# A change to a kernel

A Trainium2 kernel in Tile for eight cores. Each change is traced through the code before it is run; then its result is given, and at the end why.

## The inputs

From the reference program:

~~~python
D_MODEL = 1024
BATCH = 1
SEQ = 256
DEPTH = 1
MEM_LEN = 256
ATT_HEADS = 8
ATT_HEAD_DIM = 64
ATT_WIDTH = ATT_HEADS * ATT_HEAD_DIM
MOBA_BLOCK = 256
MOBA_TOPK = 3
QUERY_CHUNK = 32
REL_BUCKETS = 32
REL_MAX_DIST = 128
CONV_WIDTH = D_MODEL // 2
CONV_K = 3
XATT_HEADS = 4
XATT_HEAD_DIM = 128
XATT_WIDTH = XATT_HEADS * XATT_HEAD_DIM
N_BRANCH = 3
N_EXPERTS = 32
TOP_K = 4
D_EXPERT = D_MODEL
SWIGLU_LIMIT = 7.0
SWIGLU_ALPHA = 1.702
ROUTE_BLOCK = 128
EPS = 1e-5
NEG = -1e30
IN_COLS = 3 * ATT_WIDTH + 3 * CONV_WIDTH + XATT_WIDTH + N_BRANCH * D_MODEL
kernel_name = "hybrid_moba_shortconv_xattn_moe"
_drawn_inputs = setup_float32
def setup_float32(seed: int = 0) -> dict:
    key = jax.random.key(0)
    ks = jax.random.split(key, 24)
    f32 = jnp.float32
    L = DEPTH
    def nrm(k, shape, fan_in):
        return jax.random.normal(k, shape, f32) * (fan_in ** -0.5)
    def gain(k, shape):
        return 1.0 + 0.05 * jax.random.normal(k, shape, f32)
    return {
        "x": jax.random.normal(ks[0], (BATCH, SEQ, D_MODEL), f32),
        "mem": jax.random.normal(ks[1], (BATCH, MEM_LEN, D_MODEL), f32),
        "rel_bias": 0.3 * jax.random.normal(ks[2], (REL_BUCKETS, ATT_HEADS), f32),
        "norm_mix_g": gain(ks[3], (L, D_MODEL)),
        "w_in": nrm(ks[4], (L, D_MODEL, IN_COLS), D_MODEL),
        "b_gate": 0.1 * jax.random.normal(ks[5], (L, N_BRANCH, D_MODEL), f32),
        "conv_w": nrm(ks[6], (L, CONV_K, CONV_WIDTH), CONV_K),
        "norm_mem_g": gain(ks[7], (L, D_MODEL)),
        "w_mem_kv": nrm(ks[8], (L, D_MODEL, 2 * XATT_WIDTH), D_MODEL),
        "w_br_att": nrm(ks[9], (L, ATT_WIDTH, D_MODEL), ATT_WIDTH),
        "w_br_conv": nrm(ks[10], (L, CONV_WIDTH, D_MODEL), CONV_WIDTH),
        "w_br_xatt": nrm(ks[11], (L, XATT_WIDTH, D_MODEL), XATT_WIDTH),
        "w_out": nrm(ks[12], (L, D_MODEL, D_MODEL), D_MODEL),
        "norm_ffn_g": gain(ks[13], (L, D_MODEL)),
        "w_router": nrm(ks[14], (L, D_MODEL, N_EXPERTS), D_MODEL),
        "b_router": 0.01 * jax.random.normal(ks[15], (L, N_EXPERTS), f32),
        "w_gu": nrm(ks[16], (L, N_EXPERTS, D_MODEL, 2 * D_EXPERT), D_MODEL),
        "b_gu": 0.01 * jax.random.normal(ks[17], (L, N_EXPERTS, 2 * D_EXPERT), f32),
        "w_down": nrm(ks[18], (L, N_EXPERTS, D_EXPERT, D_MODEL), D_EXPERT),
        "b_down": 0.01 * jax.random.normal(ks[19], (L, N_EXPERTS, D_MODEL), f32),
        "norm_final_g": gain(ks[20], (D_MODEL,)),
    }
def setup_float32(seed=0):
    import zlib
    import numpy as np
    out = dict(_drawn_inputs(seed))
    spreads = {}
    factors = {'norm_mem_g': 3.748, 'b_router': 3.136, 'b_gu': 8.0, 'b_down': 8.0}
    for name, (base, spread) in spreads.items():
        noise = np.random.default_rng([zlib.crc32(name.encode()), seed]).standard_normal(out[name].shape)
        drawn = base * np.exp(spread * noise) if base else spread * noise
        out[name] = __import__('jax').numpy.asarray(drawn.astype(out[name].dtype))
    for name, factor in factors.items():
        out[name] = (out[name] * factor).astype(out[name].dtype)
    return out
def setup_inputs():
    return {k: jnp.asarray(v).astype(jnp.bfloat16) for k, v in setup_float32(0).items()}
~~~

## The kernel

This version passes the check below.

~~~python
import math
from contextlib import ExitStack
import ml_dtypes
import numpy as np
import concourse.bass as bass
from concourse import mybir
BF = mybir.dt.bfloat16
F32 = mybir.dt.float32
AF = mybir.ActivationFunctionType
ALU = mybir.AluOpType
AX = mybir.AxisListType
CORES = ("core_a", "core_b", "hbm")
GROUP = [list(range(8))]
D = 1024
EPS = 1e-5
NEG = -1e30
C = 64
RLEN = 384
BULK_DEPTH = 3
def input_shard_spec():
    return {
        "rel_bias": (None, CORES),
        "b_gate": (None, None, CORES),
        "conv_w": (None, None, CORES),
        "w_br_att": (None, None, CORES),
        "w_br_conv": (None, None, CORES),
        "w_br_xatt": (None, None, CORES),
        "w_out": (None, CORES, None),
        "w_gu": (None, CORES, None, None),
        "b_gu": (None, CORES, None),
        "w_down": (None, CORES, None, None),
        "b_down": (None, CORES, None),
    }
def t5_bucket(n):
    if n < 16:
        return n
    large = 16 + int(np.float32(np.log(np.float32(n / 16)) / np.float32(math.log(8.0))) * np.float32(16))
    return min(large, 31)
def constants():
    c = np.zeros((128, 640), np.float32)
    c[:, 0:128] = np.eye(128)
    c[:, 128:256] = np.eye(128)[::-1]
    c[:, 256:384] = np.triu(np.ones((128, 128)), 1)
    i = np.arange(128)
    c[:, 384:512] = (i[:, None] % 32) == (i[None, :] % 32)
    for t in range(2):
        c[i, 512 + 32 * t + 16 * t + i % 16] = 1.0
    c[:, 576:640] = np.arange(1, 65)[None, :]
    onehot = np.zeros((33, RLEN + 256), np.float32)
    for k in range(RLEN):
        d = 255 - k
        onehot[t5_bucket(d) if d >= 0 else 32, k] = 1.0
    for j in range(4):
        onehot[j, RLEN + 32 * j:RLEN + 32 * j + 32] = 1.0
        onehot[4 + j, RLEN + 128 + 32 * j:RLEN + 128 + 32 * j + 32] = 1.0
    return c.astype(ml_dtypes.bfloat16), onehot.astype(ml_dtypes.bfloat16)
def kernel(tc, ins, outs):
    nc = tc.nc
    out = outs[0]
    pid = nc.partition_id()
    cnp, ohnp = constants()
    const_d = nc.inline_tensor(cnp, name="const_tab")
    onehot_d = nc.inline_tensor(ohnp, name="onehot_tab")
    scr = nc.dram_tensor("bias_scr", [1, RLEN], BF)
    x, mem = ins["x"], ins["mem"]
    w_in, w_kv = ins["w_in"], ins["w_mem_kv"]
    with (
        tc.sbuf_pool(name="keep", bufs=1) as sp,
        tc.sbuf_pool(name="wring", bufs=13) as wp,
        tc.psum_pool(name="ps", bufs=7) as pp,
        tc.psum_pool(name="pfin", bufs=1) as pf_pool,
    ):
        phase = ExitStack()
        mp = phase.enter_context(tc.sbuf_pool(name="mix", bufs=1))
        class tp:
            @staticmethod
            def tile(shape, dt, *, name, tag, bufs=2):
                return cur[0].tile(shape, dt, name=name, tag=tag, bufs=bufs)
        cur = [mp]
        def ps(shape, dt=F32):
            return pp.tile(shape, dt, name="ps", tag="ps")
        y_src = mp.tile([128, 512], BF, name="y_src")
        y_all = sp.tile([128, 8, 512], BF, name="y_all")
        p_src = mp.tile([128, 2, 2, D], BF, name="p_src")
        p_all = sp.tile([128, 2, 2, D], BF, name="p_all")
        h_src = sp.tile([128, 256], BF, name="h_src")
        h_all = sp.tile([128, 8, 256], BF, name="h_all")
        r_src = sp.tile([32, 32], F32, name="r_src")
        r_all = sp.tile([128, 2, 32], F32, name="r_all")
        m_all = [sp.tile([128, 2, 256], BF, name=f"m_all{c}") for c in range(4)]
        f_src = sp.tile([128, 256], BF, name="f_src")
        f_all = sp.tile([128, 8, 256], BF, name="f_all")
        def ring(name):
            return wp.tile([128, 4096], BF, name=name, tag="w")
        rX, rA, rG, rB = (ring(n) for n in ("rX", "rA", "rG", "rB"))
        rH = mp.tile([128, 2, 8, 512], BF, name="rH")
        mt = rX[:, 0:2048].rearrange("p (t d) -> p t d", t=2)
        xt = rX[:, 2048:4096].rearrange("p (t d) -> p t d", t=2)
        rowA = mp.tile([16, 128], BF, name="rowA")
        rowB = mp.tile([96, 128], BF, name="rowB")
        mhalf = sp.tile([128, 2], F32, name="mhalf")
        nc.gpsimd.memset(mhalf[:], -0.5)
        tab = mp.tile([33, 1], BF, name="tab")
        nc.gpsimd.memset(tab[:], NEG)
        nc.gpsimd.memset(rowB[:], 0.0)
        nc.scalar.dma_start(out=rowA[8:16, :], in_=ins["norm_mem_g"][0].rearrange("(k p) -> k p", p=128))
        nc.scalar.dma_start(out=rowA[0:8, :], in_=ins["norm_mix_g"][0].rearrange("(k p) -> k p", p=128))
        oh = sp.tile([33, RLEN + 256], BF, name="oh")
        onehot, blk = oh[:, 0:RLEN], oh[0:8, RLEN:RLEN + 256]
        nc.gpsimd.dma_start(out=oh[:], in_=onehot_d[:, :])
        nc.gpsimd.dma_start(out=tab[0:32, :], in_=ins["rel_bias"][:, :])
        nc.sync.dma_start(out=mt, in_=mem[0].rearrange("(t p) d -> p t d", p=128))
        cst = sp.tile([128, 640], BF, name="cst")
        nc.sync.dma_start(out=cst[:], in_=const_d[:, :])
        nc.sync.dma_start(out=xt, in_=x[0].rearrange("(t p) d -> p t d", p=128))
        wB = rB[:, 0:1024].rearrange("p (k c) -> p k c", k=8)
        wX = rB[:, 1024:2048].rearrange("p (k c) -> p k c", k=8)
        wO = rB[:, 2048:3072]
        nc.sync.dma_start(out=wO, in_=ins["w_out"][0])
        nc.sync.dma_start(out=wB[0:64], in_=ins["w_br_att"][0].rearrange("(p k) c -> p k c", p=64))
        nc.sync.dma_start(out=wB[64:128], in_=ins["w_br_conv"][0].rearrange("(p k) c -> p k c", p=64))
        wK = rG[:, 3072:4096].rearrange("p (k c) -> p k c", k=8)
        nc.sync.dma_start(out=wK, in_=w_kv[0, :, bass.ds((pid >> 1) * 128, 128)].rearrange("(k p) c -> p k c", p=128))
        wQ = rA[:, 3072:4096].rearrange("p (k c) -> p k c", k=8)
        nc.sync.dma_start(out=wQ, in_=w_in[0, :, bass.ds((pid >> 1) * 128 + 3072, 128)].rearrange("(k p) c -> p k c", p=128))
        wV = rB[:, 3072:3584].rearrange("p (k c) -> p k c", k=8)
        nc.sync.dma_start(out=wV, in_=w_kv[0, :, bass.ds(pid * 64 + 512, 64)].rearrange("(k p) c -> p k c", p=128))
        wA = rA[:, 0:3072].rearrange("p (k s c) -> p k s c", k=8, s=6)
        for s in (0, 1, 2, 4, 5, 3):
            nc.sync.dma_start(
                out=wA[:, :, 2 * (s % 3) + s // 3, :],
                in_=w_in[0, :, bass.ds(pid * 64 + 512 * s, 64)].rearrange("(k p) c -> p k c", p=128),
            )
        wG = rG[:, 0:3072].rearrange("p (k b c) -> p k b c", k=8, b=3)
        for b in range(3):
            nc.sync.dma_start(
                out=wG[:, :, b, :],
                in_=w_in[0, :, bass.ds(pid * 128 + 3584 + 1024 * b, 128)].rearrange("(k p) c -> p k c", p=128),
            )
        nc.sync.dma_start(out=wX[0:64], in_=ins["w_br_xatt"][0].rearrange("(p k) c -> p k c", p=64))
        nc.sync.dma_start(out=wX[64:128], in_=ins["w_br_xatt"][0].rearrange("(p k) c -> p k c", p=64))
        xo = sp.tile([32, D], BF, name="xo")
        gains = sp.tile([8, 256], BF, name="gains")
        wR = sp.tile([128, 8, 32], BF, name="wR")
        bR = sp.tile([1, 32], BF, name="bR")
        bD = sp.tile([4, D], BF, name="bD")
        def late_loads(after):
            def load(dst, src):
                i = nc.gpsimd.dma_start(out=dst, in_=src)
                tc.add_manual_dep(
                    i.ins, after.ins.name,
                    mybir.DependencyInfo(mybir.DependencyClass.NoSync, mybir.DependencyReason.DATA),
                    reason="later than the norms",
                )
            load(rowB[0:3, :], ins["b_gate"][0])
            load(rowB[3:6, 64:128], ins["conv_w"][0])
            load(rowB[32:96, :], ins["b_gu"][0].rearrange("e (f p) -> (e f) p", p=128))
            load(scr[:, :], rrow[:])
            load(hank[:], bass.AP(scr, 0, [[1, 128], [1, 256]]))
            load(wR[:], ins["w_router"][0].rearrange("(k p) c -> p k c", p=128))
            load(bR[:], ins["b_router"][0:1, :])
            for t in range(2):
                load(xo[16 * t:16 * t + 16, :], x[0, bass.ds(pid * 16 + 128 * t, 16), :])
            load(gains[0:4, :], ins["norm_ffn_g"][0].rearrange("(j c) -> j c", j=4))
            load(gains[4:8, :], ins["norm_final_g"].rearrange("(j c) -> j c", j=4))
            load(bD[:], ins["b_down"][0])
        bulk = []
        def stream(dst, src):
            i = nc.sync.dma_start(out=dst, in_=src)
            if len(bulk) >= BULK_DEPTH:
                tc.add_manual_dep(
                    i.ins,
                    bulk[-BULK_DEPTH].ins.name,
                    mybir.DependencyInfo(mybir.DependencyClass.Sync, mybir.DependencyReason.DATA),
                    reason="bounded depth",
                )
            bulk.append(i)
        gu_w = {}
        for e in range(4):
            wge = ins["w_gu"][0, e].rearrange("(k p) f -> p k f", p=128)
            for u in range(2):
                for s in range(2):
                    t_ = wp.tile([128, 8, 512], BF, name="wt", tag="w")
                    for hk in range(2):
                        stream(t_[:, 4 * hk:4 * hk + 4, :], wge[:, 4 * hk:4 * hk + 4, 1024 * s + 512 * u:1024 * s + 512 * u + 512])
                    gu_w[e, u, s] = t_
        dn_w = {}
        for c in range(4):
            for q in range(2):
                t_ = wp.tile([128, 2, 8, 256], BF, name="wt", tag="w")
                for e in range(2):
                    wde = ins["w_down"][0, 2 * q + e].rearrange("(k p) f -> p k f", p=128)
                    for hk in range(2 if (c, q, e) == (3, 1, 1) else 1):
                        ks = slice(4 * hk, 4 * hk + 4) if (c, q, e) == (3, 1, 1) else slice(0, 8)
                        stream(t_[:, e, ks], wde[:, ks, 256 * c:256 * c + 256])
                dn_w[c, q] = t_
        ident, anti, upper = cst[:, 0:128], cst[:, 128:256], cst[:, 256:384]
        sel = [cst[:, 512:544], cst[:, 544:576]]
        iota1 = cst[:, 576:640]
        ident_f = sp.tile([128, 128], F32, name="ident_f")
        group_f = sp.tile([128, 128], F32, name="group_f")
        gcols = sp.tile([128, 16], F32, name="gcols")
        rrow = mp.tile([1, RLEN], BF, name="rrow")
        ones = sp.tile([128, 128], BF, name="ones")
        nc.gpsimd.memset(ones[:], 1.0)
        hank = mp.tile([128, 256], BF, name="hank")
        gF = sp.tile([128, 256], F32, name="gF")
        gL = sp.tile([128, 256], F32, name="gL")
        def spread_gains():
            for i, g in enumerate((gF, gL)):
                pgn = ps([128, 256])
                nc.tensor.matmul(pgn[:], lhsT=blk[:, 128 * i:128 * i + 128], rhs=gains[:], start=True, stop=True)
                nc.scalar.activation(g[:], pgn[:], AF.Copy)
        def rstd_of(ss, shape, tag):
            v = tp.tile(shape, F32, name="rv_" + tag, tag="rv_" + tag)
            nc.vector.tensor_scalar(v[:], ss, 1.0 / D, EPS, ALU.mult, ALU.add)
            r = tp.tile(shape, F32, name="rr_" + tag, tag="rr_" + tag)
            pows.append(nc.gpsimd.tensor_tensor(r[:], v[:], mhalf[:, 0:shape[1]], ALU.pow))
            return r
        pows = []
        def norm_stats(src, tag):
            ss = mp.tile([128, 2], F32, name=tag + "ss")
            nc.scalar.activation(p_src[:, 0, 0], src[:, 0, :], AF.Square, accum_out=ss[:, 0:1])
            nc.vector.scalar_tensor_tensor(p_src[:, 1, 0], src[:, 1, :], 1.0, src[:, 1, :], ALU.mult, ALU.mult, accum_out=ss[:, 1:2])
            return rstd_of(ss[:], [128, 2], tag)
        def norm_diag(r, tag):
            dg = mp.tile([128, 2, 2, 128], BF, name=tag + "dg")
            for t in range(2):
                nc.vector.tensor_scalar(dg[:, t, 0, :], ident_f[:], r[:, t:t + 1], None, ALU.mult)
            for t in range(2):
                nc.vector.scalar_tensor_tensor(dg[:, t, 1, :], ident_f[:], r[:, t:t + 1], dg[:, t, 0, :], ALU.mult, ALU.subtract)
            return dg
        def norm_T(src, dg, gcol, hT, ks):
            for k in ks:
                p_ = ps([128, 256])
                for t in range(2):
                    for h in range(2):
                        nc.tensor.matmul(
                            p_[:, 128 * t:128 * t + 128], lhsT=src[:, t, 128 * k:128 * k + 128], rhs=dg[:, t, h, :],
                            start=h == 0, stop=h == 1,
                        )
                nc.scalar.activation(hT[:, k, 0:256], p_[:], AF.Copy, scale=gcol[:, k:k + 1])
                nc.vector.scalar_tensor_tensor(hT[:, k, 256:512], p_[:], gcol[:, k:k + 1], hT[:, k, 0:256], ALU.mult, ALU.subtract)
        with tc.collective(
            replica_groups=GROUP,
            shared_outs=[y_all[:], p_all[:], h_all[:], r_all[:], f_all[:]] + [m[:] for m in m_all],
            sems=9,
        ) as cc:
            sem_y, sem_p, sem_h, sem_r, sem_f = cc.sems[0:5]
            sem_m = cc.sems[5:9]
            E = mybir.EngineType
            mT, hT = rH[:, 1], rH[:, 0]
            with tc.manual_schedule(engines={E.PE, E.DVE, E.Activation, E.Pool}):
                rm = norm_stats(mt, "m")
                nc.vector.tensor_copy(ident_f[:], ident)
                dgm = norm_diag(rm, "m")
                ptr = ps([128, 16], BF)
                nc.tensor.transpose(ptr[:], rowA[:], ident[0:16, 0:16])
                nc.vector.tensor_copy(gcols[:], ptr[:])
                rx = norm_stats(xt, "x")
                norm_T(mt, dgm, gcols[:, 8:16], mT, range(0, 3))
                dgx = norm_diag(rx, "x")
                norm_T(mt, dgm, gcols[:, 8:16], mT, range(3, 8))
                norm_T(xt, dgx, gcols[:, 0:8], hT, range(8))
                pr = ps([1, RLEN])
                nc.tensor.matmul(pr[:], lhsT=tab[:], rhs=onehot, start=True, stop=True)
                nc.vector.tensor_copy(rrow[:], pr[:])
                late_loads(pows[1])
            nc.vector.tensor_copy(group_f[:], cst[:, 384:512])
            def project(dst, w, act, lo=True):
                n = 2 if lo else 1
                for k in range(8):
                    for h in range(n):
                        nc.tensor.matmul(dst, lhsT=w(k), rhs=act[:, k, 256 * h:256 * h + 256], start=k + h == 0, stop=k == 7 and h == n - 1)
            def split(dst, src, rows=slice(0, 128), scale=None):
                nc.scalar.activation(dst[rows, 0], src, AF.Copy)
                nc.vector.tensor_tensor(dst[rows, 1], src, dst[rows, 0], ALU.subtract)
            def softmax_rows(p_, n, scale, out, lo):
                m = tp.tile([128, 1], F32, name="sm", tag="sm")
                nc.vector.tensor_reduce(m[:], p_[:, 0:n], AX.X, ALU.max)
                nm = tp.tile([128, 1], F32, name="snm", tag="snm")
                nc.vector.tensor_scalar(nm[:], m[:], -scale, None, ALU.mult)
                e = tp.tile([128, 256], F32, name="se", tag="se")
                s_ = tp.tile([128, 1], F32, name="ssum", tag="ssum")
                nc.scalar.activation(e[:, 0:n], p_[:, 0:n], AF.Exp, bias=nm[:], scale=scale, accum_out=s_[:])
                ri = tp.tile([128, 1], F32, name="sri", tag="sri")
                nc.vector.reciprocal(ri[:], s_[:])
                nc.vector.tensor_scalar(out[:, 0, 0:n], e[:, 0:n], ri[:], None, ALU.mult)
                if lo:
                    nc.vector.scalar_tensor_tensor(out[:, 1, 0:n], e[:, 0:n], ri[:], out[:, 0, 0:n], ALU.mult, ALU.subtract)
            pk = ps([128, 256])
            project(pk[:], lambda k: wK[:, k, :], mT)
            xk = mp.tile([128, 2, 256], BF, name="xk")
            split(xk, pk[:])
            pq = ps([128, 256])
            project(pq[:], lambda k: wQ[:, k, :], hT)
            xq = mp.tile([128, 2, 256], BF, name="xq")
            split(xq, pq[:])
            pxv = ps([128, 2, 64])
            for t in range(2):
                for k in range(8):
                    for h in range(2):
                        o = 256 * h + 128 * t
                        nc.tensor.matmul(pxv[:, t, :], lhsT=mT[:, k, o:o + 128], rhs=wV[:, k, :], start=k + h == 0, stop=k + h == 8)
            xv = mp.tile([128, 2, 2, 64], BF, name="xv")
            split(xv, pxv[:])
            pbx = []
            for t in range(2):
                sc = ps([128, 256])
                for i, (a, b) in enumerate(((0, 0), (0, 1), (1, 0))):
                    nc.tensor.matmul(sc[:], lhsT=xq[:, a, 128 * t:128 * t + 128], rhs=xk[:, b, :], start=i == 0, stop=i == 2)
                pb = mp.tile([128, 2, 256], BF, name=f"pbx{t}")
                softmax_rows(sc, 256, 1.0 / math.sqrt(128.0), pb, True)
                pbx.append(pb)
            P = []
            for s in range(3):
                p_ = ps([128, 256])
                project(p_[:], lambda k: wA[:, k, 2 * s:2 * s + 2, :].rearrange("p s c -> p (s c)"), hT)
                P.append(p_)
            qT = mp.tile([64, 256], BF, name="qT")
            nc.scalar.activation(qT[:], P[0][0:64, :], AF.Copy, scale=0.125)
            kT = mp.tile([64, 256], BF, name="kT")
            nc.vector.tensor_copy(kT[:], P[1][0:64, :])
            vT = mp.tile([64, 256], BF, name="vT")
            nc.scalar.activation(vT[:], P[2][0:64, :], AF.Copy)
            ptr = ps([128, 96], BF)
            nc.tensor.transpose(ptr[:], rowB[:], ident[0:96, 0:96])
            cols = sp.tile([128, 96], F32, name="cols")
            nc.vector.tensor_copy(cols[:], ptr[:])
            hbg = mp.tile([128, 3], F32, name="hbg")
            nc.vector.tensor_scalar(hbg[:], cols[:, 0:3], 0.5, 0.0, ALU.mult, ALU.add)
            uT = mp.tile([128, 256], F32, name="uT")
            nc.scalar.activation(uT[64:128, :], P[2][64:128, :], AF.Copy)
            z = mp.tile([128, 258], F32, name="z")
            nc.gpsimd.memset(z[64:128, 0:2], 0.0)
            nc.vector.tensor_tensor(z[64:128, 2:258], P[1][64:128, :], uT[64:128, :], ALU.mult)
            ya = mp.tile([128, 256], F32, name="ya")
            nc.vector.tensor_scalar(ya[64:128, :], z[64:128, 2:258], cols[64:128, 5:6], None, ALU.mult)
            nc.vector.scalar_tensor_tensor(ya[64:128, :], z[64:128, 1:257], cols[64:128, 4:5], ya[64:128, :], ALU.mult, ALU.add)
            nc.vector.scalar_tensor_tensor(ya[64:128, :], z[64:128, 0:256], cols[64:128, 3:4], ya[64:128, :], ALU.mult, ALU.add)
            nc.vector.tensor_tensor(y_src[64:128, 0:256], P[0][64:128, :], ya[64:128, :], ALU.mult)
            pba = []
            for t in range(2):
                n = 128 * (t + 1)
                sc = ps([128, 256])
                nc.tensor.matmul(sc[:, 0:n], lhsT=qT[:, 128 * t:128 * t + 128], rhs=kT[:, 0:n], start=True, stop=False)
                nc.tensor.matmul(sc[:, 0:n], lhsT=anti, rhs=hank[:, 128 - 128 * t:128 - 128 * t + n], start=False, stop=True)
                pb = mp.tile([128, 1, 256], BF, name=f"pba{t}")
                softmax_rows(sc, n, 1.0, pb, False)
                pba.append(pb)
            pxa = ps([128, 128])
            for t in range(2):
                pt = ps([128, 4, 128], BF)
                for i in range(4):
                    nc.tensor.transpose(pt[:, i, :], pbx[t][:, i // 2, 128 * (i % 2):128 * (i % 2) + 128], ident)
                pT = mp.tile([128, 2, 2, 128], BF, name=f"pTx{t}")
                (nc.vector.tensor_copy if t else nc.scalar.copy)(pT[:].rearrange("p a b c -> p (a b) c"), pt[:])
                terms = [(v, h, b) for v, h in ((0, 0), (0, 1), (1, 0)) for b in range(2)]
                for i, (v, h, b) in enumerate(terms):
                    nc.tensor.matmul(pxa[64 * t:64 * t + 64, :], lhsT=xv[:, v, b, :], rhs=pT[:, h, b, :], start=i == 0, stop=i == 5)
            nc.scalar.activation(y_src[:, 256:384], pxa[:], AF.Copy)
            nc.vector.tensor_tensor(y_src[:, 384:512], pxa[:], y_src[:, 256:384], ALU.subtract)
            pv = ps([128, 2, 64], BF)
            for t in range(2):
                nc.tensor.transpose(pv[:, t, :], vT[:, 128 * t:128 * t + 128], ident[0:64, 0:64])
            vS = mp.tile([128, 2, 64], BF, name="vS")
            nc.vector.tensor_copy(vS[:], pv[:])
            pt = ps([128, 3, 128], BF)
            nc.tensor.transpose(pt[:, 0, :], pba[0][:, 0, 0:128], ident)
            for b in range(2):
                nc.tensor.transpose(pt[:, 1 + b, :], pba[1][:, 0, 128 * b:128 * b + 128], ident)
            pTa = mp.tile([128, 3, 128], BF, name="pTa")
            nc.scalar.activation(pTa[:], pt[:], AF.Copy)
            patt = ps([64, 256])
            nc.tensor.matmul(patt[:, 0:128], lhsT=vS[:, 0, :], rhs=pTa[:, 0, :], start=True, stop=True)
            for b in range(2):
                nc.tensor.matmul(patt[:, 128:256], lhsT=vS[:, b, :], rhs=pTa[:, 1 + b, :], start=b == 0, stop=b == 1)
            nc.vector.tensor_copy(y_src[0:64, 0:256], patt[:])
            inc = 0
            for b in (1, 0):
                half = slice(64 * b, 64 * b + 64)
                inc += cc.remote_dma_broadcast_einops(y_all[half], y_src[half], remote_sem=sem_y, repeat="R (p j) f -> S (R p) j f", sizes={"p": 8})
            cc.wait_inc(sem_y, inc, acquire=[y_all[:]])
            spread_gains()
            th = []
            for b in range(3):
                pg = ps([128, 256])
                for k in range(8):
                    nc.tensor.matmul(pg[:], lhsT=wG[:, k, b, :], rhs=hT[:, k, 0:256], start=k == 0, stop=k == 7)
                t_ = mp.tile([128, 256], F32, name=f"th{b}")
                nc.scalar.activation(t_[:], pg[:], AF.Tanh, bias=hbg[:, b:b + 1], scale=0.5)
                th.append(t_)
            po = [ps([128, 256]), ps([128, 256]), ps([128, 128]), ps([128, 128])]
            for r in range(8):
                st = dict(start=r == 0, stop=r == 7)
                nc.tensor.matmul(po[0][:], lhsT=wB[0:64, r, :], rhs=y_all[0:64, r, 0:256], **st)
                nc.tensor.matmul(po[1][:], lhsT=wB[64:128, r, :], rhs=y_all[64:128, r, 0:256], **st)
            for r in range(8):
                for h in range(2):
                    st = dict(start=r + h == 0, stop=r + h == 8)
                    o = 256 + 128 * h
                    nc.tensor.matmul(po[2][:], lhsT=wX[0:64, r, :], rhs=y_all[0:64, r, o:o + 128], **st)
                    nc.tensor.matmul(po[3][:], lhsT=wX[64:128, r, :], rhs=y_all[64:128, r, o:o + 128], **st)
            g0 = mp.tile([128, 256], F32, name="g0")
            nc.vector.scalar_tensor_tensor(g0[:], th[0][:], 1.0, po[0][:], ALU.add, ALU.mult)
            g1 = mp.tile([128, 256], F32, name="g1")
            nc.vector.scalar_tensor_tensor(g1[:], th[1][:], 1.0, po[1][:], ALU.add, ALU.mult)
            nc.vector.tensor_tensor(g0[:], g0[:], g1[:], ALU.add)
            for t in range(2):
                ts = slice(128 * t, 128 * t + 128)
                g2 = mp.tile([128, 128], F32, name=f"g2{t}")
                nc.vector.scalar_tensor_tensor(g2[:], th[2][:, ts], 1.0, po[2 + t][:], ALU.add, ALU.mult)
                mg0 = mp.tile([128, 128], F32, name=f"mg0{t}")
                nc.vector.tensor_tensor(mg0[:], g0[:, ts], g2[:], ALU.add)
                mg = mp.tile([128, 2, 128], BF, name=f"mg{t}")
                nc.scalar.activation(mg[:, 0, :], mg0[:], AF.Copy, scale=0.5)
                nc.vector.scalar_tensor_tensor(mg[:, 1, :], mg0[:], 0.5, mg[:, 0, :], ALU.mult, ALU.subtract)
                for h in range(2):
                    hs = slice(512 * h, 512 * h + 512)
                    p_ = ps([128, 512])
                    for l in range(2):
                        nc.tensor.matmul(p_[:], lhsT=mg[:, l, :], rhs=wO[:, hs], start=l == 0, stop=l == 1)
                    nc.scalar.activation(p_src[:, t, 0, hs], p_[:], AF.Copy)
                    nc.vector.tensor_tensor(p_src[:, t, 1, hs], p_[:], p_src[:, t, 0, hs], ALU.subtract)
            inc = cc.remote_dma_broadcast_einops(p_all[:], p_src[:], remote_sem=sem_p, rearrange="R (S p) t l c -> S (R p) t l c")
            cc.wait_inc(sem_p, inc, acquire=[p_all[:]])
            px = ps([128, 256])
            for j in range(4):
                nc.tensor.matmul(px[32 * j:32 * j + 32, :], lhsT=ident[0:32, 0:32], rhs=xo[:, 256 * j:256 * j + 256], start=True, stop=False, tile_position=(0, 32 * j))
            for i, (t, l) in enumerate(((0, 0), (0, 1), (1, 0), (1, 1))):
                for j in range(4):
                    nc.tensor.matmul(px[32 * j:32 * j + 32, :], lhsT=sel[t], rhs=p_all[:, t, l, 256 * j:256 * j + 256], start=False, stop=i == 3, tile_position=(0, 32 * j))
            x2 = sp.tile([128, 256], F32, name="x2")
            nc.vector.tensor_copy(x2[:], px[:])
            def own_rstd(v, tag):
                jk = tp.tile([128, 256], F32, name="jk", tag="jk")
                ss = tp.tile([128, 1], F32, name="oss", tag="oss")
                nc.vector.scalar_tensor_tensor(jk[:], v[:], 1.0, v[:], ALU.mult, ALU.mult, accum_out=ss[:])
                pg_ = ps([128, 1])
                nc.tensor.matmul(pg_[:], lhsT=group_f[:], rhs=ss[:], start=True, stop=True)
                return rstd_of(pg_[:], [128, 1], tag)
            r2 = own_rstd(x2, "r2")
            h2 = sp.tile([128, 256], F32, name="h2")
            nc.vector.scalar_tensor_tensor(h2[:], x2[:], r2[:], gF[:], ALU.mult, ALU.mult)
            nc.scalar.activation(h_src[:], h2[:], AF.Copy)
            inc = cc.remote_dma_broadcast_einops(h_all[:], h_src[:], remote_sem=sem_h, repeat="R (a p) c -> S (R p) a c", sizes={"p": 16})
            cc.wait_inc(sem_h, inc, acquire=[h_all[:]])
            wRf = sp.tile([128, 8, 32], F32, name="wRf")
            nc.scalar.activation(wRf[:], wR[:], AF.Copy)
            ph = ps([128, 2, 128])
            for h in range(2):
                nc.tensor.transpose(ph[:, h, :], h2[:, 128 * h:128 * h + 128], ident_f[:])
            h2T = sp.tile([128, 2, 128], F32, name="h2T")
            nc.vector.tensor_copy(h2T[:], ph[:])
            pl = ps([32, 32])
            nc.tensor.matmul(pl[:], lhsT=ones[0:1, 0:32], rhs=bR[:], start=True, stop=False)
            for j in range(4):
                for h in range(2):
                    nc.tensor.matmul(pl[:], lhsT=h2T[:, h, 32 * j:32 * j + 32], rhs=wRf[:, 2 * j + h, :], start=False, stop=j + h == 4)
            lg = sp.tile([32, 32], F32, name="lg")
            nc.vector.tensor_copy(lg[:], pl[:])
            top = sp.tile([32, 8], F32, name="top")
            nc.vector.max(top[:], lg[:])
            ntop = sp.tile([32, 1], F32, name="ntop")
            nc.vector.tensor_scalar(ntop[:], top[:, 0:1], -1.0, None, ALU.mult)
            el = sp.tile([32, 32], F32, name="el")
            nc.scalar.activation(el[:], lg[:], AF.Exp, bias=ntop[:])
            em = sp.tile([32, 32], F32, name="em")
            es = sp.tile([32, 1], F32, name="es")
            nc.vector.scalar_tensor_tensor(em[:], lg[:], top[:, 3:4], el[:], ALU.is_ge, ALU.mult, accum_out=es[:])
            er = sp.tile([32, 1], F32, name="er")
            nc.vector.reciprocal(er[:], es[:])
            nc.vector.tensor_scalar(r_src[:], em[:], er[:], None, ALU.mult)
            inc = cc.remote_dma_broadcast_einops(r_all[:], r_src[:], remote_sem=sem_r, repeat="R (t p) e -> S (R p) t e", sizes={"p": 16})
            cc.wait_inc(sem_r, inc, acquire=[r_all[:]])
            phase.close()
            phase = ExitStack()
            ep = phase.enter_context(tc.sbuf_pool(name="moe", bufs=1, reuse_waits="tile"))
            cur[0] = ep
            wo = ep.tile([128, 2, 4], F32, name="wo")
            nc.vector.tensor_copy(wo[:], r_all[:, :, bass.ds(pid * 4, 4)])
            mk = ep.tile([128, 2, 4], BF, name="mk")
            nc.vector.tensor_scalar(mk[:], wo[:], 0.0, None, ALU.is_gt)
            ppos = ps([128, 2, 4])
            nc.tensor.matmul(ppos[:, 0, :], lhsT=upper, rhs=mk[:, 0, :], start=True, stop=True)
            nc.tensor.matmul(ppos[:, 1, :], lhsT=ones[:], rhs=mk[:, 0, :], start=True, stop=False)
            nc.tensor.matmul(ppos[:, 1, :], lhsT=upper, rhs=mk[:, 1, :], start=False, stop=True)
            pos = ep.tile([128, 2, 4], F32, name="pos")
            nc.vector.scalar_tensor_tensor(pos[:], ppos[:], 1.0, mk[:], ALU.add, ALU.mult)
            pm = ep.tile([128, 2, 4, C], BF, name="pm")
            pw = ep.tile([128, 2, 4, C], BF, name="pw")
            wh = ep.tile([128, 2, 4], F32, name="wh")
            nc.vector.tensor_scalar(wh[:], wo[:], 0.5, None, ALU.mult)
            for t in range(2):
                for e in range(4):
                    nc.vector.tensor_scalar(pm[:, t, e, :], iota1, pos[:, t, e:e + 1], None, ALU.is_equal)
            for t in range(2):
                for e in range(4):
                    nc.gpsimd.tensor_scalar(pw[:, t, e, :], pm[:, t, e, :], wh[:, t, e:e + 1], None, ALU.mult)
            wob = ep.tile([128, 2, 4], BF, name="wob")
            nc.vector.tensor_copy(wob[:], wo[:])
            xg = ep.tile([128, 8, 4 * C], BF, name="xg")
            for k in range(8):
                p_ = ps([128, 4 * C])
                for t in range(2):
                    nc.tensor.matmul(p_[:], lhsT=h_all[:, (k // 2) * 2 + t, 128 * (k % 2):128 * (k % 2) + 128], rhs=pm[:, t].rearrange("p e s -> p (e s)"), start=t == 0, stop=t == 1)
                if k % 2:
                    nc.scalar.activation(xg[:, k, :], p_[:], AF.Copy)
                else:
                    nc.vector.tensor_copy(xg[:, k, :], p_[:])
            ppw = ps([128, 2, 2, 128], BF)
            for q in range(2):
                for t in range(2):
                    nc.tensor.transpose(ppw[:, q, t, :], pw[:, t, 2 * q:2 * q + 2, :].rearrange("p e s -> p (e s)"), ident)
            pwT = ep.tile([128, 2, 2, 128], BF, name="pwT")
            nc.scalar.activation(pwT[:], ppw[:], AF.Copy)
            pwo = ps([4, 2, 128], BF)
            for t in range(2):
                nc.tensor.transpose(pwo[:, t, :], wob[:, t, :], ident)
            woT = ep.tile([4, 2, 128], BF, name="woT")
            nc.scalar.activation(woT[:], pwo[:], AF.Copy)
            m_src = [ep.tile([128, 2, 256], BF, name=f"m_src{c}") for c in range(4)]
            act = []
            for e in range(4):
                a_ = ep.tile([128, 8, C], BF, name=f"act{e}")
                act.append(a_)
                for u in range(2):
                    pg = [ps([128, 4, C]), ps([128, 4, C])]
                    for s in range(2):
                        for f in range(4):
                            for k in range(8):
                                nc.tensor.matmul(pg[s][:, f, :], lhsT=gu_w[e, u, s][:, k, 128 * f:128 * f + 128], rhs=xg[:, k, C * e:C * e + C], start=k == 0, stop=k == 7)
                    bg = cols[:, 32 + 16 * e + 4 * u:32 + 16 * e + 4 * u + 4]
                    bl = cols[:, 32 + 16 * e + 8 + 4 * u:32 + 16 * e + 8 + 4 * u + 4]
                    g_ = tp.tile([128, 4, C], F32, name="gg", tag="gg")
                    nc.vector.tensor_tensor(g_[:], pg[0][:], bg.unsqueeze(2).to_broadcast([128, 4, C]), ALU.add)
                    nc.vector.tensor_scalar(g_[:], g_[:], 7.0, None, ALU.min)
                    t_ = tp.tile([128, 4, C], F32, name="gt", tag="gt")
                    nc.scalar.activation(t_[:], g_[:], AF.Tanh, scale=0.851)
                    l_ = tp.tile([128, 4, C], F32, name="gl", tag="gl")
                    nc.vector.tensor_tensor(l_[:], pg[1][:], bl.unsqueeze(2).to_broadcast([128, 4, C]), ALU.add)
                    nc.vector.tensor_scalar(l_[:], l_[:], 7.0, -7.0, ALU.min, ALU.max)
                    nc.vector.scalar_tensor_tensor(g_[:], t_[:], 1.0, g_[:], ALU.add, ALU.mult)
                    nc.vector.scalar_tensor_tensor(a_[:, 4 * u:4 * u + 4, :], l_[:], 1.0, g_[:], ALU.add, ALU.mult)
            pfin = pf_pool.tile([128, 256], F32, name="pfin")
            for c in range(4):
                pc = ps([128, 2, 256])
                ys = []
                for q in range(2):
                    py = ps([128, 256])
                    order = [(k, e) for k in range(8) for e in range(2)]
                    if (c, q) == (3, 1):
                        order = [(k, e) for e in range(2) for k in range(8)]
                    if True:
                        for k, e in order:
                            nc.tensor.matmul(py[C * e:C * e + C, :], lhsT=act[2 * q + e][:, k, :], rhs=dn_w[c, q][:, e, k, :], start=k == 0, stop=k == 7)
                    y_ = tp.tile([128, 256], BF, name="yy", tag="yy", bufs=4)
                    if q:
                        nc.scalar.activation(y_[:], py[:], AF.Copy)
                    else:
                        nc.vector.tensor_copy(y_[:], py[:])
                    ys.append(y_)
                for t in range(2):
                    nc.tensor.matmul(pc[:, t, :], lhsT=woT[:, t, :], rhs=bD[:, 256 * c:256 * c + 256], start=True, stop=False)
                    for q in range(2):
                        nc.tensor.matmul(pc[:, t, :], lhsT=pwT[:, q, t, :], rhs=ys[q][:], start=False, stop=q == 1)
                nc.vector.tensor_copy(m_src[c][:, 0, :], pc[:, 0, :])
                nc.scalar.activation(m_src[c][:, 1, :], pc[:, 1, :], AF.Copy)
                inc = cc.remote_dma_broadcast_einops(m_all[c][:], m_src[c][:], remote_sem=sem_m[c], rearrange="R (S p) t c -> S (R p) t c")
                cc.wait_inc(sem_m[c], inc, acquire=[m_all[c][:]])
                for t in range(2):
                    nc.tensor.matmul(pfin[32 * c:32 * c + 32, :], lhsT=sel[t], rhs=m_all[c][:, t, :], start=t == 0, stop=t == 1, tile_position=(0, 32 * c))
            xf = ep.tile([128, 256], F32, name="xf")
            nc.vector.tensor_tensor(xf[:], pfin[:], x2[:], ALU.add)
            rf = own_rstd(xf, "rf")
            nc.vector.scalar_tensor_tensor(f_src[:], xf[:], rf[:], gL[:], ALU.mult, ALU.mult)
            inc = cc.remote_dma_broadcast_einops(f_all[:], f_src[:], remote_sem=sem_f, repeat="R (a p) c -> S (R p) a c", sizes={"p": 16})
            cc.wait_inc(sem_f, inc, acquire=[f_all[:]])
            fv = f_all[:].rearrange("p (j t) c -> p t j c", t=2)
            for t in range(2):
                eng = nc.sync if t else nc.scalar
                eng.dma_start(out=out[0, 128 * t:128 * t + 128, :].rearrange("p (j c) -> p j c", j=4), in_=fv[:, t])
        phase.close()
~~~

## The check

Each version is built for the chip and then run in the instruction-level simulator with its race detector on. The run must end, and the outputs must be finite and agree with the reference within bounds. A version can fail by a data race, a semaphore race, a deadlock, NaN or inf, wrong values, a read of memory that it has not written, or a refusal by the build. The simulator fills memory that was never written with NaN and refuses most reads of bytes that still belong to an earlier tile. Tile gives a tile its slot at its first write; tiles of one tag take their slots in the order in which the code first writes them, while other ready work may be reordered; a deadlock over slots is found when the kernel is built. The race detector takes semaphore waits and drains, with what follows from them, as order. Queue order serves between TensorE's matmuls and transposes, except in the row-tile case below; on another engine it does not order a compute instruction's write after an earlier compute instruction's read, whatever the distance. It also counts as data races, when nothing orders them, two engines on one PSUM bank and 32-partition quadrant, reads included; two matmuls from different row tiles of one tiling mode into one bank and quadrant; and two Pool instructions in which different Q7 cores both read or both write the same 16 partitions, the cores being counted from each operand's start partition. A wait on an engine's compute instruction covers its earlier compute instructions. Most reads of SBUF or PSUM bytes last written under another tensor's name are refused, padding included.

## Change 1, to the kernel above

~~~diff
--- before.py
+++ after.py
@@ -66,7 +66,7 @@
     w_in, w_kv = ins["w_in"], ins["w_mem_kv"]
     with (
         tc.sbuf_pool(name="keep", bufs=1) as sp,
-        tc.sbuf_pool(name="wring", bufs=13) as wp,
+        tc.sbuf_pool(name="wring", bufs=15) as wp,
         tc.psum_pool(name="ps", bufs=7) as pp,
         tc.psum_pool(name="pfin", bufs=1) as pf_pool,
     ):
@@ -92,14 +92,15 @@
         f_all = sp.tile([128, 8, 256], BF, name="f_all")
         def ring(name):
             return wp.tile([128, 4096], BF, name=name, tag="w")
-        rX, rA, rG, rB = (ring(n) for n in ("rX", "rA", "rG", "rB"))
-        rH = mp.tile([128, 2, 8, 512], BF, name="rH")
+        rX, rA, rM, rH, rG, rB = (ring(n) for n in ("rX", "rA", "rM", "rH", "rG", "rB"))
         mt = rX[:, 0:2048].rearrange("p (t d) -> p t d", t=2)
         xt = rX[:, 2048:4096].rearrange("p (t d) -> p t d", t=2)
         rowA = mp.tile([16, 128], BF, name="rowA")
         rowB = mp.tile([96, 128], BF, name="rowB")
         mhalf = sp.tile([128, 2], F32, name="mhalf")
         nc.gpsimd.memset(mhalf[:], -0.5)
+        for r in (rM, rH):
+            nc.gpsimd.memset(r[:, 0:2], 0.0)
         tab = mp.tile([33, 1], BF, name="tab")
         nc.gpsimd.memset(tab[:], NEG)
         nc.gpsimd.memset(rowB[:], 0.0)
@@ -249,7 +250,7 @@
             sem_y, sem_p, sem_h, sem_r, sem_f = cc.sems[0:5]
             sem_m = cc.sems[5:9]
             E = mybir.EngineType
-            mT, hT = rH[:, 1], rH[:, 0]
+            mT, hT = (r[:].rearrange("p (k c) -> p k c", k=8) for r in (rM, rH))
             with tc.manual_schedule(engines={E.PE, E.DVE, E.Activation, E.Pool}):
                 rm = norm_stats(mt, "m")
                 nc.vector.tensor_copy(ident_f[:], ident)
@@ -260,12 +261,12 @@
                 rx = norm_stats(xt, "x")
                 norm_T(mt, dgm, gcols[:, 8:16], mT, range(0, 3))
                 dgx = norm_diag(rx, "x")
-                norm_T(mt, dgm, gcols[:, 8:16], mT, range(3, 8))
-                norm_T(xt, dgx, gcols[:, 0:8], hT, range(8))
                 pr = ps([1, RLEN])
                 nc.tensor.matmul(pr[:], lhsT=tab[:], rhs=onehot, start=True, stop=True)
                 nc.vector.tensor_copy(rrow[:], pr[:])
                 late_loads(pows[1])
+                norm_T(mt, dgm, gcols[:, 8:16], mT, range(3, 8))
+                norm_T(xt, dgx, gcols[:, 0:8], hT, range(8))
             nc.vector.tensor_copy(group_f[:], cst[:, 384:512])
             def project(dst, w, act, lo=True):
                 n = 2 if lo else 1
~~~

### Trace

1. Hunks in order.
 - `bufs=15`: tag `"w"` gains two 8192-byte slots.
 - `rH` leaves `mix`; `rM` and `rH` become ring tiles.
 - Two Pool memsets write `r[:, 0:2]` of `rM` and `rH`.
 - `mT`, `hT` become 8x512 views of `rM` and `rH`.
 - The `pr` matmul, the `rrow` copy and `late_loads(pows[1])` move ahead of the last 13 `norm_T` trips; the `ps` tag order changes.

2. Space, in bytes per partition, rounding tiles to 32. `keep`: the collective buffers through `f_all` are 30080; `mhalf` through `bD` bring 37856; `ident_f` through `gL` bring 41248; `cols`, `x2`, `h2`, `wRf`, `h2T` bring 45728; the small router tiles bring 46240. `wring`: 15 x 8192 = 122880. Together 169120.

3. `mix` without `rH`: `y_src` and `p_src` 9216; rows, `tab`, `rrow`, `hank` to 11040; statistics and diagonals to 13536; softmax tags to 15840; `xk` through `pbx` to 20448; q/k/v and conv tiles to 25120; `pba` through `pTa` to 29216; `th` and the gate tiles to 37408; `jk` and `oss` to 39520. Sum 208640. The Trainium skill's SBUF page gives about 208 KiB usable, so about 4,200 remain. The old sum is the same: 16384 left `mix` and 16384 entered the ring.

4. The `moe` phase lost no `rH` of its own, so there the growth is real. Its tiles: small ones 160, `pm`/`pw` 2048, `xg` 4096, `pwT`/`woT` 1536, `m_src` 4096, `act` 4096, `gg`/`gt`/`gl` 6144, `yy` 2048, `xf` 1024, `jk` and the rest 2240: 27488. With 169120 it makes 196608, which fits.

5. Slots of `"w"`. First writes in code order: `rM` and `rH` (memsets), `rX` (`mt`), `rB` (`wO`), `rG` (`wK`), `rA` (`wQ`), then 16 `gu_w` and 8 `dn_w` tiles: 30 tiles on 15 slots. Without the memsets `rM` would be first written after the stream tiles; `for r in (rM, rH)` puts it first. Streams 1 to 9 take free slots, 10 to 15 need the six ring tiles back, and 16 to 24 need streams 1 to 9.

6. Can that wait close a cycle? `rM` is last read by the `pxv` matmuls, `rH` by the gate matmuls `rhs=hT[:, k, 0:256]`, `rB` by `rhs=wO[:, hs]`. Those operands come from initial loads, Pool loads and collectives, none from a stream tile. Stream 16, `gu_w[3,1,1]`, needs `gu_w[0,0,0]`, whose readers need only `xg` and its own bytes. Stream 24, `dn_w[3,1]`, needs stream 9, `gu_w[2,0,0]`, read before any down matmul. The dependency on `bulk[-BULK_DEPTH]` points backward. No cycle.

7. Are all ring bytes of `mT`/`hT` written before being read? For k=0, 3 and 7 `norm_T` writes columns 0:256 (ScalarE) and 256:512 (VectorE) of row k; eight rows cover 4096 elements. The generator yields `rM` as `mT`, `rH` as `hT`, matching the names. The memset's two columns are rewritten by ScalarE at k=0, an overlap that Tile orders, as the memset and activation name the same tile.

8. Pool neighbours: memsets of `mhalf`, `rM`, `rH`, `tab`, in different tiles, each starting at partition 0, so no cores exchange partitions. A 2-element bf16 memset into SBUF is legal.

9. Moved block: are its inputs ready? `tab` and `oh` come by Pool DMAs queued earlier. `pows[1]` exists, since `rx = norm_stats(xt, "x")` precedes. `rrow` is copied before `load(scr[:, :], rrow[:])`, and `hank`, `wR`, `bD` are created above the call. `rowB` is read only by the later transpose.

10. Does the forced order hang? PE runs `ptr`, three `norm_T` tiles, `pr`. DVE runs `dgx`, which needs the second pow, then the `rrow` copy, which needs `pr`. Pool runs both pows before any late load; the `scr` load then waits for DVE, and no later DVE step within the block waits on that load. The chain runs one way.

11. PSUM: `pr` is the fifth `ps` tile of seven, 1536 bytes, in a fresh bank. The twelfth tile, a later `norm_T`, reuses it after the `rrow` copy releases it. So the K=33 matmul and a full-row one are separated by a VectorE read, and no bank is shared unordered.

12. `moe` tiles now lie over small `mix` tiles where `rH` was. Their readers precede the router exchange, and `reuse_waits="tile"` makes new writes wait per tile.

13. Weighing: no fault remains. The riskiest access is a stream DMA into the slot of `rH`, which the gate matmuls read late; slot release after those matmuls closes it. The small SBUF margin equals the old one. The forecast is a pass.

Verdict before the run: it passes the check (chance of passing: 88 in 100).

### Result

The version passed the check.

## Why change 1 passed

A near version deadlocked:

~~~text
concourse.bass_interp.DeadlockException: Deadlock detected!
Tile ps_346 (needed by I-347, InstMatmult from kernel.py::237) is waiting for a slot of tag 'ps' (without tag= or offset=, a tile's tag is its name) of pool 'ps' (bufs=7); all of that tag's slots are held by ps_284, ps_291, ps_298, ps_310, ps_325, ps_332, ps_339.
Tile wt_207 (needed by I-208, InstDMACopy from kernel.py::168) is waiting for a slot of tag 'w' of pool 'wring' (bufs=15); all of that tag's slots are held by rA_131, rB_135, rG_134, rX_130, wt_174, wt_177, wt_180, wt_183, wt_186, wt_189, wt_192, wt_195, wt_198, wt_201, wt_204.
[cut]
~~~

From that version to this one:

~~~diff
--- before.py
+++ after.py
@@ -100,4 +100,6 @@
         mhalf = sp.tile([128, 2], F32, name="mhalf")
         nc.gpsimd.memset(mhalf[:], -0.5)
+        for r in (rM, rH):
+            nc.gpsimd.memset(r[:, 0:2], 0.0)
         tab = mp.tile([33, 1], BF, name="tab")
         nc.gpsimd.memset(tab[:], NEG)
~~~

The version holds because `rM` and `rH` get their ring slots early. By the slot rule in the check's text, a tile takes its slot at its first write, and tiles of one tag are first written in code order. The line `for r in (rM, rH):` with its memset makes both claims before any `stream` DMA, so nine slots stay for the first nine weight tiles.

The near version lacks only that loop. Its message lists fifteen holders of `'w'`: `rA_131`, `rB_135`, `rG_134`, `rX_130` and eleven `wt` tiles. `rM` and `rH` are absent: their first write is then the ScalarE `nc.scalar.activation(hT[:, k, 0:256], ...)` in `norm_T`, behind all 24 weight tiles. `wt_207` waits for a slot. `rX` is still read by `norm_T`, and the other three hold weights for the later projections, gates and output matmul, all behind `norm_T`. The weight tiles need their expert matmuls. `norm_T` cannot empty PSUM without `rM`, so seven `ps` tiles stay held and `ps_346` waits too. `ps_310` is likely `pr`, whose `rrow` copy stands behind the blocked VectorE work in the manual order.

With the slots claimed, each ring tile is released by readers that need no stream tile.

The trace in hindsight. The forecast was right. Step 5 decided it: it lists the 30 tiles of tag `"w"` and says "Without the memsets `rM` would be first written after the stream tiles"; the near run confirms that. Step 6 closes the cycle question for 15 slots. The space sums recount exactly: 208640 and 196608 bytes, about 4,200 under the limit for the first. Step 12 rests on a guess about where the builder places `moe` tiles and on the meaning of `reuse_waits`, which no printed line defines. The pass settles, for this build and simulator, the narrow space margin and the moved `pr` block. Whether the chip agrees is not run.

To carry over. When a change moves a scratch tile into a tag shared with streamed weights, find its first write in code order: if it comes after more streamed tiles than the ring has free slots, and the held tiles need that scratch to be released, the build deadlocks.
